# A change to a kernel

A Trainium2 kernel in Tile for eight cores. Each change is traced through the code before it is run; then its result is given, and at the end why.

## The inputs

From the reference program:

~~~python
D_MODEL = 1024
BATCH = 1
SEQ = 1024
DEPTH = 2
GRID_W = 64
CTX_LEN = 256
MIX_W = D_MODEL
N_MIXERS = 4
BR_W = MIX_W // N_MIXERS
HEAD_DIM = 64
RET_HEADS = BR_W // HEAD_DIM
SG_HEADS = BR_W // HEAD_DIM
GDN_HEADS = BR_W // HEAD_DIM
RET_CHUNK = 128
SG_CHUNK = 128
GDN_CHUNK = 64
CONV_W = 3
ROPE_BASE = 10000.0
EPS = 1e-6
SEGMENTS = (BR_W,) * 15 + (GDN_HEADS,) * 4
IN_W = 15 * BR_W + 4 * GDN_HEADS
kernel_name = 'hybrid_parallel_mixer_dit_block'
flip_time = functools.partial(jnp.flip, axis=1)
_drawn_inputs = setup_float32
def setup_float32(seed: int = 0) -> dict:
    key = jax.random.key(0)
    ks = jax.random.split(key, 18)
    def nrm(k, shape, s):
        return jax.random.normal(k, shape, jnp.float32) * s
    dt = jnp.exp(jax.random.uniform(ks[16], (DEPTH, 2, GDN_HEADS), jnp.float32,
                                    minval=math.log(1e-3), maxval=math.log(1e-1)))
    return {
        'x': nrm(ks[0], (BATCH, SEQ, D_MODEL), 1.0),
        'c': nrm(ks[1], (BATCH, D_MODEL), 1.0),
        'ctx': nrm(ks[2], (BATCH, CTX_LEN, D_MODEL), 1.0),
        'c_ctx': nrm(ks[3], (D_MODEL,), 1.0),
        'w_mod': nrm(ks[4], (DEPTH, D_MODEL, 3 * D_MODEL), 0.5 * D_MODEL ** -0.5),
        'b_mod': nrm(ks[5], (DEPTH, 3 * D_MODEL), 0.02),
        'g_pre': 1.0 + nrm(ks[6], (DEPTH, D_MODEL), 0.02),
        'g_post': 1.0 + nrm(ks[7], (DEPTH, D_MODEL), 0.02),
        'w_in': nrm(ks[8], (DEPTH, D_MODEL, IN_W), D_MODEL ** -0.5),
        'w_out': nrm(ks[9], (DEPTH, MIX_W, D_MODEL), MIX_W ** -0.5),
        'ret_norm_g': 1.0 + nrm(ks[10], (DEPTH, BR_W), 0.02),
        'sg_w': nrm(ks[11], (DEPTH, SG_HEADS, SG_CHUNK, SG_CHUNK), SG_CHUNK ** -0.5),
        'sg_b': 1.0 + nrm(ks[12], (DEPTH, SG_HEADS, SG_CHUNK), 0.1),
        'sc_conv_w': nrm(ks[13], (DEPTH, CONV_W, BR_W), CONV_W ** -0.5),
        'gdn_conv_w': nrm(ks[14], (DEPTH, CONV_W, 3 * BR_W), CONV_W ** -0.5),
        'gdn_a_log': jnp.log(jax.random.uniform(ks[15], (DEPTH, 2, GDN_HEADS), jnp.float32, minval=1.0, maxval=16.0)),
        'gdn_dt_bias': dt + jnp.log(-jnp.expm1(-dt)),
        'gdn_norm_g': 1.0 + nrm(ks[17], (DEPTH, HEAD_DIM), 0.02),
    }
def setup_float32(seed=0):
    import zlib
    import numpy as np
    out = dict(_drawn_inputs(seed))
    spreads = {}
    factors = {'g_pre': 3.583,
     'g_post': 6.805,
     'ret_norm_g': 8.0,
     'sg_b': 4.108,
     'gdn_a_log': 2.736,
     'gdn_norm_g': 8.0}
    for name, (base, spread) in spreads.items():
        noise = np.random.default_rng([zlib.crc32(name.encode()), seed]).standard_normal(out[name].shape)
        drawn = base * np.exp(spread * noise) if base else spread * noise
        out[name] = __import__('jax').numpy.asarray(drawn.astype(out[name].dtype))
    for name, factor in factors.items():
        out[name] = (out[name] * factor).astype(out[name].dtype)
    return out
def setup_inputs():
    return {k: jnp.asarray(v).astype(jnp.bfloat16) for k, v in setup_float32(0).items()}
~~~

## The kernel

This version passes the check below. Parts that the changes do not touch are left out, as marked.

~~~python
import numpy as np
import ml_dtypes
from concourse import bass, mybir
ACT = mybir.ActivationFunctionType
OP = mybir.AluOpType
AX = mybir.AxisListType
BF = mybir.dt.bfloat16
F32 = mybir.dt.float32
I32 = mybir.dt.int32
EPS = 1e-6
GROUP = [list(range(8))]
FQ = 388
CH = 10
LVL = (2, 4, 8, 16)
NBC = 13
def input_shard_spec():
    eight = ("core_a", "core_b", "hbm")
    return {
        "w_mod": (None, None, eight),
        "b_mod": (None, eight),
    }
def _tables():
    bf = ml_dtypes.bfloat16
    i = np.arange(128)
    A, B = i[:, None], i[None, :]
    cb = np.zeros((8, 128, NBC, 128), np.float32)
    cf = np.zeros((8, 128, 268), np.float32)
    inv = 10000.0 ** (-np.arange(16) / 16.0)
    for p in range(8):
        d, h = p // 4, p % 4
        le = (A <= B) if d == 0 else (A >= B)
        gt = (A > B) if d == 0 else (A < B)
        cb[p, :, 0] = le
        cb[p, :, 1] = gt
        cb[p, :, 2] = np.where(gt, 0, -1e30)
        cb[p, :, 3] = np.where(le, 0, -1e30)
        cb[p, :, 4] = np.eye(128)
        lo = lambda s: ((A // (2 * s) == B // (2 * s)) & (A // s % 2 == 1) & (B // s % 2 == 0)).astype(np.float32)
        low = lambda s: lo(s) if d == 0 else lo(s).T
        cb[p, :, 5] = low(1).T
        cb[p, :, 6] = -1.0 * le
        for n, s in enumerate(LVL):
            cb[p, :, 7 + n] = low(s).T
        cb[p, :, 11] = (A // 32 != B // 32).astype(np.float32)
        gam = 1.0 - 2.0 ** (-5.0 - h)
        df = (B - A) if d == 0 else (A - B)
        cb[p, :, 12] = np.where(le, gam ** np.maximum(df, 0).astype(np.float64), 0) * 0.125
        t = p * 128 + i
        for half, pos in ((0, t // 64), (1, t % 64)):
            ang = pos[:, None] * inv
            cf[p, :, half * 32 : half * 32 + 16] = np.cos(ang)
            cf[p, :, half * 32 + 16 : half * 32 + 32] = np.cos(ang)
            cf[p, :, 64 + half * 32 : 64 + half * 32 + 16] = -np.sin(ang)
            cf[p, :, 64 + half * 32 + 16 : 64 + half * 32 + 32] = np.sin(ang)
        cf[p, :, 128] = gam ** (127.0 - i if d == 0 else i) * 0.125
        cf[p, :, 129] = gam ** (i + 1.0 if d == 0 else 128.0 - i)
        cf[p, :, 130] = gam**128
        cf[p, :, 132:138] = 1.0
        if p == 0:
            cf[p, :, [132, 134]] = 0.0
        if p == 7:
            cf[p, :, [133, 137]] = 0.0
        cf[p, :, 140:268] = A % 32 == B % 32
    sel = np.zeros((4, 2, 128), np.float32)
    for t in range(2):
        for f in range(128):
            sel[2 * t + f // 64, t, f] = 1
    return cb.astype(bf), cf, sel.astype(bf)
def kernel(tc, ins, outs):
    nc = tc.nc
    out = outs[0]
    cbn, cfn, seln = _tables()
    cb_d = nc.inline_tensor(cbn.reshape(8 * 128, NBC * 128), name="cbtab")
    cf_d = nc.inline_tensor(cfn.reshape(8 * 128, 268), name="cftab")
    sel_d = nc.inline_tensor(seln.reshape(4, 256), name="seltab")
    pid = nc.partition_id()
    pool_cm = tc.sbuf_pool(name="sb", bufs=1)
    wk_cm = tc.sbuf_pool(name="wk", bufs=2)
    psA_cm = tc.psum_pool(name="psA", bufs=5)
    psB_cm = tc.psum_pool(name="psB", bufs=3)
    with pool_cm as P, wk_cm as W2, psA_cm as PA, psB_cm as PB:
        uid = [0]
        def sb(shape, dt=BF, tag=None, pool=None):
            uid[0] += 1
            n = tag or f"t{uid[0]}"
            return (pool or P).tile(list(shape), dt, name=f"{n}_{uid[0]}", tag=n)
        def psa(shape, dt=F32):
            uid[0] += 1
            return PA.tile(list(shape), dt, name=f"pa{uid[0]}", tag="pa")
        def psb(shape, dt=F32):
            uid[0] += 1
            return PB.tile(list(shape), dt, name=f"pb{uid[0]}", tag="pb")
        tog = [0]
        def evac(o, i):
            tog[0] ^= 1
            if tog[0]:
                nc.vector.tensor_copy(out=o, in_=i)
            else:
                nc.scalar.copy(out=o, in_=i)
        def mm(o, l, r, s, e):
            nc.tensor.matmul(o, lhsT=l, rhs=r, start=s, stop=e, skip_group_check=True)
        V, S, GP = nc.vector, nc.scalar, nc.gpsimd
        def warm(n, rhs):
            ps = psb([128, rhs.shape[-1]])
            for _ in range(n):
                mm(ps[:], ones[:], rhs, True, True)
        def tt(o, a, b, op, eng=None):
            (eng or V).tensor_tensor(out=o, in0=a, in1=b, op=op)
        def rsq(o, i, add):
            sh = list(o.shape)
            it = 3 if sh[1] > 16 else 2
            xx = W2.tile(sh, F32, name=f"rx{uid[0]}", tag=f"rx{sh[1]}", bufs=(1 if sh[1] > 100 else 2))
            t = W2.tile(sh, F32, name=f"rt{uid[0]}", tag=f"rt{sh[1]}", bufs=(1 if sh[1] > 100 else 2))
            uid[0] += 1
            V.tensor_scalar(out=xx[:], in0=i, scalar1=add, scalar2=None, op0=OP.add)
            V.tensor_scalar(out=t[:].bitcast(I32), in0=xx[:].bitcast(I32), scalar1=1, scalar2=None, op0=OP.arith_shift_right)
            V.tensor_scalar(out=o.bitcast(I32), in0=t[:].bitcast(I32), scalar1=-1.0, scalar2=float(0x5F3759DF), op0=OP.mult, op1=OP.add)
            for _ in range(it):
                tt(t[:], o, o, OP.mult)
                V.scalar_tensor_tensor(out=t[:], in0=t[:], scalar=-0.5, in1=xx[:], op0=OP.mult, op1=OP.mult)
                V.scalar_tensor_tensor(out=o, in0=t[:], scalar=1.5, in1=o, op0=OP.add, op1=OP.mult)
        epst = sb([128, 2], F32)
        V.memset(epst[:, 0:1], EPS)
        V.memset(epst[:, 1:2], 1024.0 * EPS)
        def rsqs(o, i, scale, e):
            np_ = list(o.shape)[0]
            S.activation(out=o, in_=i, func=ACT.Sqrt, scale=scale, bias=epst[0:np_, e : e + 1])
            V.reciprocal(out=o, in_=o)
        wm = [None, None]
        wmv = ins["w_mod"].rearrange("l (k p) c -> l p k c", p=128)
        win = ins["w_in"].rearrange("l (k p) c -> l p k c", p=128)
        wov = ins["w_out"].rearrange("l (k p) c -> l p k c", p=128)
        cb = sb([128, NBC, 128])
        cbr = cb_d[bass.ds(pid * 128, 128), :]
        pc = sb([54, 128])
        pv = sb([54, 128])
        q = nc.scalar
        q.dma_start(out=pc[0:8, :], in_=ins["c"][0].rearrange("(a b) -> a b", b=128))
        q.dma_start(out=pc[8:16, :], in_=ins["c_ctx"].rearrange("(a b) -> a b", b=128))
        q.dma_start(out=cb[:, 4, :], in_=cbr[:, 512:640])
        q.dma_start(out=pc[16:22, :], in_=ins["b_mod"].rearrange("l (a b) -> (l a) b", b=128))
        wm[0] = sb([128, 8, 384], tag="LM")
        nc.sync.dma_start(out=wm[0][:], in_=wmv[0])
        q = nc.sync
        q.dma_start(out=pc[22:38, :], in_=ins["g_pre"].rearrange("l (a b) -> (l a) b", b=128))
        q.dma_start(out=pc[38:54, :], in_=ins["g_post"].rearrange("l (a b) -> (l a) b", b=128))
        x_tm = sb([128, 1024], tag="KT")
        nc.sync.dma_start(out=x_tm[:], in_=ins["x"][0][bass.ds(pid * 128, 128), :])
        c_tm = sb([38, 1024], tag="XTt")
        cin = ins["ctx"][0]
        for c in range(2):
            nc.sync.dma_start(out=c_tm[c * 16 : c * 16 + 16, :], in_=cin[bass.ds(pid * 16 + c * 128, 16), :])
        nx_, pv_ = (pid + 1) % 8, (pid + 7) % 8
        nc.sync.dma_start(out=c_tm[32:33, :], in_=ins["x"][0][bass.ds(pv_ * 128 + 127, 1), :])
        nc.sync.dma_start(out=c_tm[33:34, :], in_=ins["x"][0][bass.ds(nx_ * 128, 1), :])
        for c in range(2):
            lo_ = pv_ * 16 + 15 if c == 0 else pid * 16 + 127
            hi_ = pid * 16 + 16 if c == 0 else nx_ * 16 + 128
            nc.sync.dma_start(out=c_tm[34 + 2 * c : 35 + 2 * c, :], in_=cin[bass.ds(lo_, 1), :])
            nc.sync.dma_start(out=c_tm[35 + 2 * c : 36 + 2 * c, :], in_=cin[bass.ds(hi_, 1), :])
        cf = sb([128, 268], F32)
        nc.sync.dma_start(out=cf[:], in_=cf_d[bass.ds(pid * 128, 128), :])
        q.dma_start(out=pv[16:52, :], in_=ins["gdn_conv_w"].rearrange("l w (a b) -> (l w a) b", b=128))
        q.dma_start(out=pv[4:16, :], in_=ins["sc_conv_w"].rearrange("l w (a b) -> (l w a) b", b=128))
        q.dma_start(out=pv[0:4, :], in_=ins["ret_norm_g"].rearrange("l (a b) -> (l a) b", b=128))
        for j in range(2):
            q.dma_start(out=pv[52:54, j * 64 : j * 64 + 64], in_=ins["gdn_norm_g"][:, :])
        bc = sb([128, 4, 8])
        q.dma_start(
            out=bc[:, 0:2, :],
            in_=ins["gdn_a_log"].rearrange("l d h -> (l d h)").unsqueeze(0).to_broadcast([128, 16]).rearrange("p (l f) -> p l f", l=2),
        )
        q.dma_start(
            out=bc[:, 2:4, :],
            in_=ins["gdn_dt_bias"].rearrange("l d h -> (l d h)").unsqueeze(0).to_broadcast([128, 16]).rearrange("p (l f) -> p l f", l=2),
        )
        sel = sb([4, 2, 128])
        sgb = sb([4, 2, 128])
        wA, wB, wC, wO, sgw = [None] * 2, [None] * 2, [None] * 2, [None] * 2, [None] * 2
        def gate(dst, src):
            S.copy(out=dst, in_=src)
        def load_A(l, g=None, g1=None):
            wA[l] = sb([128, 8, 768], tag="wA")
            if l == 0:
                nc.sync.dma_start(out=wA[l][:, 0:4], in_=win[l][:, 0:4, 0:768])
            if g is not None:
                gate(wA[l][0:1, 4, 0:1], g())
            elif g1 is not None:
                gate(wA[l][0:1, :, :].rearrange("p (a b) f -> p a b f", a=2)[:, :, 0, 0], g1.to_broadcast([1, 2]))
            if l:
                nc.sync.dma_start(out=wA[l][:, 0:4], in_=win[l][:, 0:4, 0:768])
            nc.sync.dma_start(out=wA[l][:, 4:8], in_=win[l][:, 4:8, 0:768])
        def load_B(l):
            wB[l] = sb([128, 8, 784], tag="wB")
            for k in range(0, 8, 2):
                nc.sync.dma_start(out=wB[l][:, k : k + 2, 0:768], in_=win[l][:, k : k + 2, 2816:3584])
            nc.sync.dma_start(out=wB[l][:, :, 768:784], in_=win[l][:, :, 3840:3856])
        CG = ((512, 1280, 512), (0, 768, 512), (2048, 3584, 256), (1024, 1792, 512), (1536, 2304, 512))
        def load_C(l, groups, g=None):
            if 0 in groups:
                wC[l] = sb([128, 8, 2304], tag="wC")
                sgw[l] = sb([128, 4, 128], tag="sgw")
            for n in groups:
                o, c0, w = CG[n]
                if g is not None:
                    gate(wC[l][0:1, 0, o : o + 1], g)
                nc.sync.dma_start(out=wC[l][:, :, o : o + w], in_=win[l][:, :, c0 : c0 + w])
                if n == 0:
                    nc.sync.dma_start(out=sgw[l][:], in_=ins["sg_w"][l].rearrange("h i j -> i h j"))
        def load_O(l, g=None):
            wO[l] = sb([128, 8, 1024], tag="wO")
            if g is not None:
                gate(wO[l][0:1, :, :].rearrange("p (a b) f -> p a b f", a=4)[:, :, 0, 0], g.to_broadcast([1, 4]))
            for k in range(0, 8, 2):
                nc.sync.dma_start(out=wO[l][:, k : k + 2], in_=wov[l][:, k : k + 2])
        ID = cb[:, 4]
        ones = sb([128, 128])
# ... lines 218 to 220 left out
        PC = sb([128, 54], F32)
# ... lines 222 to 224 left out
        S.activation(out=ct1[:], in_=PC[:, 0:16], func=ACT.Tanh, scale=0.5)
# ... lines 226 to 228 left out
        GS, SH, GG = [None] * 2, [None] * 2, [None] * 2
        mas = [None, None]
        def modulation(l):
# ... lines 232 to 237 left out
            ma = sb([128, 8, 6], F32)
            with tc.collective(replica_groups=GROUP, shared_outs=[ma[:]], sems=1) as cc:
                (r,) = cc.sems
                inc = cc.remote_dma_broadcast_einops(ma[:], ms[:].rearrange("p j v -> p (j v)"), remote_sem=r, repeat="R p f -> S p R f")
                cc.wait_inc(r, inc, acquire=[ma[:]])
            mas[l] = ma
            mo = sb([128, 2, 24], F32)
# ... lines 245 to 256 left out
            GS[l], SH[l], GG[l] = gs, mo, gg
            return ma
        XN = []
        ss0 = sb([128, 2], F32)
# ... lines 261 to 272 left out
        for a in ((0, 512), (640, NBC * 128)):
            nc.sync.dma_start(out=cb[:].rearrange("p a b -> p (a b)")[:, a[0] : a[1]], in_=cbr[:, a[0] : a[1]])
        load_B(0)
        q = nc.sync
        wm[1] = sb([128, 8, 384], tag="QKT")
        nc.sync.dma_start(out=wm[1][:], in_=wmv[1])
        load_C(0, (0, 1))
        xc_tm = sb([128, 256])
        for g in range(4):
            for c in range(2):
                q.dma_start(
                    out=xc_tm[g * 32 + c * 16 : g * 32 + c * 16 + 16, :],
                    in_=cin[bass.ds(pid * 16 + c * 128, 16), g * 256 : g * 256 + 256],
                )
        q.dma_start(out=sel[:].rearrange("p a b -> p (a b)"), in_=sel_d[:, :])
# ... lines 288 to 290 left out
        PV = sb([128, 54], F32)
# ... lines 292 to 294 left out
        S.activation(out=neas[:], in_=bc[:, 0:2, :], func=ACT.Exp)
# ... lines 296 to 301 left out
        def diag_g(l, eng):
            for n in range(18):
                (eng or (V, GP)[n % 2]).tensor_scalar(out=dgv[:, n, :], in0=ID, scalar1=(PV1 if l else PV)[:, 16 + 18 * l + n : 17 + 18 * l + n], scalar2=None, op0=OP.mult)
        def diag_s(l, eng, g):
            PS = sb([128, 12], F32, tag="PS")
            gate(PS[0:1, :], g.to_broadcast([1, 12]))
            eng.tensor_copy(out=PS[:], in_=PV[:, 4:16])
            for n in range(6):
                eng.tensor_scalar(out=dsv[:, n, :], in0=ID, scalar1=PS[:, 6 * l + n : 6 * l + n + 1], scalar2=None, op0=OP.mult)
        def gate_rows(l):
# ... lines 312 to 324 left out
            if l == 0:
# ... lines 326 to 329 left out
                S.copy(out=gb[:, 1024:1280], in_=ps[:].rearrange("p k f -> p (k f)"))
            return gb
        hE = sb([128, 10, 8, 6])
        GP.memset(hE[:], 0.0)
# ... lines 334 to 341 left out
        AB = sb([128, 8, FQ])
        OB = sb([128, 8, 128])
        OC = sb([128, 2, 128])
        def layer(l):
            last = l == 1
            gs, mo, gg = GS[l], SH[l], GG[l]
            nea = neas[:, l, :]
# ... lines 349 to 389 left out
            if l == 1:
# ... lines 391 to 397 left out
                V.tensor_copy(out=edc[:, :, :, 1], in_=hxc[:, :, :, 15])
                with tc.collective(replica_groups=GROUP, shared_outs=[hE[:, 1:9]], sems=1) as cc:
                    (r,) = cc.sems
                    inc = cc.remote_dma_broadcast_einops(hE[:, 1:9], ed[:], remote_sem=r, repeat="R p k t -> S p R k t")
                    cc.wait_inc(r, inc, acquire=[hE[:, 1:9]])
            for k in range(8):
                if k % 2 == 0:
# ... lines 405 to 425 left out
            if l == 1:
                lo = hE[:, bass.ds(pid, 1)]
                hi = hE[:, bass.ds(pid + 2, 1)]
                GP.tensor_copy(out=hT[:, :, 0:1], in_=lo[:, 0, :, 1:2])
                GP.tensor_copy(out=hc[:, :, :, 0], in_=lo[:, 0, :, 2:6].rearrange("p k (c t) -> p k c t", c=2)[:, :, :, 1])
# ... lines 431 to 435 left out
            AC = sb([32, 8, FQ], tag="G2")
            yT = sb([128, 8, 160], tag="yT")
            Wd = 130 if last else 166
            z4 = sb([128, 4, 166], tag="z4")
            gu = sb([128, 2, 166], tag="gu")
# ... lines 441 to 447 left out
            def pop(n=1):
                for _ in range(n):
                    if todo:
                        todo.pop(0)()
            def proj(c0, done):
                hold = []
                def half_(t):
                    if t == 0:
                        hold.append(psb([128, 2, Wd]))
                    ps = hold[0]
                    for k in range(8):
                        mm(ps[:, t, :], wC[l][:, k, c0 + t * 128 : c0 + t * 128 + 128], hT[:, k, 0:Wd], k == 0, k == 7)
                    if t == 1:
                        done(ps)
                todo.append(lambda: half_(0))
                todo.append(lambda: half_(1))
            def toks(ap):
                return ap[:, :, 1:129], ap[:, :, 130:166].rearrange("p n (c t) -> p n c t", c=2)[:, :, :, 1:17]
            def silu_to(dst):
                return lambda ps: S.activation(out=dst[:, :, 0:Wd], in_=ps[:], func=ACT.Silu)
            def values(n, np_, lh):
                vp = psb([np_, 256])
                for k in range(8):
                    mm(vp[:], lh(k), wC[l][:, k, 512:768], k == 0, k == 7)
                gv = sb([np_, 256], F32, tag=f"gv{n}")
                S.activation(out=gv[:], in_=vp[:], func=ACT.Gelu_apprx_tanh)
# ... lines 474 to 481 left out
                if n == 1:
                    vx = sb([128, 2, 256], tag="vx")
                    with tc.collective(replica_groups=GROUP, shared_outs=[vx[:]], sems=1) as cc:
                        (r,) = cc.sems
                        inc = cc.remote_dma_broadcast_einops(vx[:], vn[:], remote_sem=r, repeat="R (c p) f -> S (R p) c f", sizes={"c": 2})
                        cc.wait_inc(r, inc, acquire=[vx[:]])
                    vns[2] = vx
            def sg_weights():
                sp = psb([128, 4, 128], BF)
                for h in range(4):
                    nc.tensor.transpose(sp[:, h], sgw[l][:, h], ID)
                S.copy(out=sgT[:], in_=sp[:])
            def sg_tokens():
                gzl, _ = toks(gz[:])
                sp = psb([128, 2, 128])
                for t in range(2):
                    mm(sp[:, t], sel[:, t], sgb[:, l], True, False)
                    for j in range(2):
                        h = 2 * t + j
                        mm(sp[j * 64 : j * 64 + 64, t], vns[0][:, h * 64 : h * 64 + 64], sgT[:, h], False, True)
                tt(yT[:, 2:4, 0:128], sp[:], gzl, OP.mult)
            def sg_context():
                _, gzc = toks(gz[:])
                sgS = sb([128, 4, 16], tag="sgS")
                GP.tensor_copy(out=sgS[:], in_=sgT[:, :, bass.ds(pid * 16, 16)])
                sbS = sb([4, 16], tag="sbS")
                GP.tensor_copy(out=sbS[:], in_=sgb[:, l, bass.ds(pid * 16, 16)])
                sp = psb([128, 2, 2, 16])
                for t in range(2):
# ... lines 511 to 517 left out
            def conv():
                bzl, bzc = toks(bz[:])
                cvp = psb([128, 2, 166])
                for t in range(2):
                    for i in range(3):
                        mm(cvp[:, t, 1 : Wd - 1], dsv[:, i * 2 + t, :], ch[:, t, i : i + Wd - 2], i == 0, i == 2)
                tt(yT[:, 4:6, 0:128], cvp[:, :, 1:129], bzl, OP.mult)
                if not last:
                    cvc = cvp[:, :, 130:166].rearrange("p n (c t) -> p n c t", c=2)[:, :, :, 1:17]
                    tt(yT[:, 4:6, 128:160].rearrange("p n (c t) -> p n c t", c=2), cvc, bzc, OP.mult)
            todo.append(lambda: values(0, 128, hl))
            if not last:
                todo.append(lambda: values(1, 32, lambda k: hx[:, k]))
            proj(256, lambda ps: S.activation(out=gu[:, :, 0:Wd], in_=ps[:], func=ACT.Gelu_apprx_tanh))
            proj(0, silu_to(z4[:, 0:2]))
            proj(2048, silu_to(z4[:, 2:4]))
            def gz_done(ps):
                silu_to(gz)(ps)
                tt(gz[:, :, 0:Wd], gz[:, :, 0:Wd], gu[:, :, 0:Wd], OP.mult, GP)
# ... lines 537 to 573 left out
            def center(dst, src, n, np_):
                v4 = src.rearrange("p (h f) -> p h f", f=64)
                V.tensor_reduce(out=vm[0:np_, n], in_=v4, axis=AX.X, op=OP.add)
                V.tensor_scalar(out=vm[0:np_, n], in0=vm[0:np_, n], scalar1=-1.0 / 64, scalar2=None, op0=OP.mult)
                tt(dst[:, 0:4, 256:320], v4, vm[0:np_, n].unsqueeze(2).to_broadcast([np_, 4, 64]), OP.add)
            half = lambda t, a, b, m: t[:, :, 0:384].rearrange("p s (q m f) -> p s q m f", q=3, m=2)[:, a:b, :, m, :]
            center(AB, rv[:], 0, 128)
            V.tensor_copy(out=half(AB, 4, 8, 0), in_=half(AB, 0, 4, 0))
            xa = sb([128, 2, 8], F32, tag="xa")
            GP.memset(xa[:], 0.0)
# ... lines 584 to 611 left out
            def gproj(g):
                gp_ = psa([128, 2, 166])
                for t in range(2):
                    for k in range(8):
                        mm(gp_[:, t, :], wB[l][:, k, (g * 2 + t) * 128 : (g * 2 + t) * 128 + 128], hT[:, k, :], k == 0, k == 7)
                evac(pg[:, g * 2 : g * 2 + 2, :], gp_[:])
            def gconv(g):
                cp = psa([128, 2, 164])
                for t in range(2):
                    for i in range(3):
                        mm(cp[:, t, :], dgv[:, i * 6 + g * 2 + t, :], pg[:, g * 2 + t, i : i + 164], i == 0, i == 2)
                th = sb([128, 2, 164], F32, tag="X")
                S.activation(out=th[:], in_=cp[:], func=ACT.Tanh, scale=0.5)
                V.scalar_tensor_tensor(out=sg6[:, g * 2 : g * 2 + 2, 0:164], in0=th[:], scalar=1.0, in1=cp[:], op0=OP.add, op1=OP.mult)
                GP.tensor_copy(
                    out=sgc[:, g * 2 : g * 2 + 2].rearrange("p g (c t) -> p g c t", c=2),
                    in_=sg6[:, g * 2 : g * 2 + 2, 130:166].rearrange("p g (c t) -> p g c t", c=2)[:, :, :, 0:16],
                )
# ... lines 630 to 662 left out
            center(AC, cv[:], 1, 32)
            V.tensor_copy(out=half(AC, 4, 8, 0), in_=half(AC, 0, 4, 0))
            gtok(2, 0)
            gtok(2, 1)
# ... lines 667 to 670 left out
            for n, (np_, dst) in enumerate(((128, AB), (32, AC))):
                tm = tms[n]
                for a in range(2):
# ... lines 674 to 678 left out
                    )
                V.tensor_copy(out=half(dst, 4, 8, 1)[:, :, 0:2], in_=half(dst, 0, 4, 1)[:, :, 0:2])
            RB = sb([128, CH, FQ], tag="RB")
            with tc.collective(replica_groups=GROUP, shared_outs=[RB[:]], sems=2) as cc:
                r1, r2 = cc.sems
                i1 = cc.remote_dma_broadcast_einops(RB[:, 2:10], AB[:], remote_sem=r1, rearrange="R p S f -> S p R f")
                i2 = cc.remote_dma_broadcast_einops(
                    RB[:, 0:2], AC[:], remote_sem=r2, rearrange="R (c p) S f -> S (R p) c f", sizes={"c": 2}
                )
                cc.wait_inc(r1, i1, acquire=[RB[:, 2:10]])
                cc.wait_inc(r2, i2, acquire=[RB[:, 0:2]])
            if l == 0:
                modulation(1)
            gb = gate_rows(l)
            pop(9 if last else 6)
            if l == 0:
                load_C(0, (2, 3, 4), RB[0:1, 2, 0:1])
# ... lines 696 to 706 left out
            KB = sb([128, CH, 64], tag="KB")
            tt(KB[:], RB[:, :, 192:256], bcol(nbe[:]), OP.mult)
            batches = [(0, 4), (4, 7), (7, 10)]
            QKT = sb([128, CH, 3, 128], tag="QKT")
            def rb_transposes(n):
                for a, b in ((0, 5), (5, 10)):
                    tp = psa([128, b - a, 128], BF)
                    for c in range(a, b):
                        nc.tensor.transpose(tp[:, c - a, :], RB[:, c, n * 128 : n * 128 + 128], ID)
                    evac(QKT[:, a:b, n], tp[:])
# ... lines 717 to 723 left out
            ET = sb([128, CH, 128], tag="ET")
            UI, NUI = cb[:, 0], cb[:, 6]
            def decay(a, b):
                nb = b - a
                pe = psa([128, nb, 128])
                mm(pe[:], ID, cb[:, 3].unsqueeze(1).to_broadcast([128, nb, 128]), True, False)
                for q in range(2):
                    mm(pe[:], NUI, ghl[:, q, a:b].unsqueeze(2).to_broadcast([128, nb, 128]), False, False)
                for c in range(a, b):
                    for q in range(2):
                        mm(pe[:, c - a], ghl[:, q, c : c + 1].to_broadcast([128, 128]), UI, False, q == 1)
                S.activation(out=ET[:, a:b], in_=pe[:], func=ACT.Exp)
            decay(*batches[0])
            KBT = sb([128, CH, 128], tag="E")
# ... lines 738 to 747 left out
            QS = sb([128, CH, 128], tag="QS")
            KT = sb([128, CH, 128], tag="KT")
            VB = sb([128, CH, 128], tag="VB")
            LT = sb([128, CH, 128], tag="LT")
            L = sb([128, CH, 128], tag="L")
            LM = sb([128, 4, CH, 128], tag="LM")
            X = sb([128, CH, 128], tag="X")
            XTt = sb([128, CH, 128], tag="XTt")
            PR = sb([128, CH, 128], tag="PR")
            PG = sb([128, CH, 128], tag="PG")
            kg = lambda c: QKT[64:128, c, 1, :]
            bcm = lambda m, nb: cb[:, m].unsqueeze(1).to_broadcast([128, nb, 128])
            for a, b in batches:
                nb = b - a
                sl = slice(a, b)
                kk = psa([128, nb, 128])
                for c in range(a, b):
# ... lines 765 to 772 left out
            tt(KT[:, :, 64:128], RB[:, :, 192:256], bcol(eg[:, 1]), OP.mult, GP)
            tt(QS[:, :, 64:128], RB[:, :, 64:128], bcol(eg[:, 0]), OP.mult, GP)
            V.tensor_scalar(out=KT[:, :, 0:64], in0=RB[:, :, 128:192], scalar1=cf[:, 128:129], scalar2=None, op0=OP.mult)
            V.tensor_scalar(out=QS[:, :, 0:64], in0=RB[:, :, 0:64], scalar1=cf[:, 129:130], scalar2=None, op0=OP.mult)
            if l == 0:
                gate(PV1[0:1, 0:1], LM[0:1, 3, CH - 1, 0:1])
                V.tensor_copy(out=PV1[:], in_=PV[:])
                diag_g(1, GP)
            diag_s(l, GP, LM[0:1, 3, CH - 1, 0:1])
            pop(1)
            for a, b in batches:
                lp = psa([128, b - a, 128], BF)
                for c in range(a, b):
                    nc.tensor.transpose(lp[:, c - a], XTt[:, c], ID)
                S.copy(out=X[:, a:b], in_=lp[:])
            pop(1)
            U = sb([128, CH, 128], tag="E")
            for n in range(4):
                for a, b in batches:
                    nb = b - a
                    sl = slice(a, b)
                    pu = psa([128, nb, 128])
                    for c in range(a, b):
                        mm(pu[:, c - a], LM[:, n, c], X[:, c], True, True)
                    tt(U[:, sl], pu[:], bcm(4, nb), OP.add)
                if n == 1:
                    for a, b in batches:
                        lp = psa([128, b - a, 128], BF)
                        for c in range(a, b):
                            nc.tensor.transpose(lp[:, c - a], LT[:, c], ID)
                        evac(L[:, a:b], lp[:])
                elif n == 2:
                    rb_transposes(0)
                else:
                    pop(1)
                for a, b in batches:
                    nb = b - a
                    sl = slice(a, b)
                    if n < 3:
                        px = psa([128, nb, 128])
                        for c in range(a, b):
                            mm(px[:, c - a], XTt[:, c], U[:, c], True, True)
                        S.copy(out=X[:, sl], in_=px[:])
                    px = psa([128, nb, 128])
                    for c in range(a, b):
                        mm(px[:, c - a], U[:, c], XTt[:, c], True, True)
                    if a == 0:
                        V.tensor_copy(out=XTt[:, sl], in_=px[:])
                    else:
                        S.copy(out=XTt[:, sl], in_=px[:])
            s0 = sb([128, CH, 128], tag="E")
            NN = sb([128, CH, 128], tag="LM")
            UW = sb([128, CH, 128], tag="LO")
            for a, b in batches:
                nb = b - a
                sl = slice(a, b)
                ps = psa([128, nb, 128])
                for c in range(a, b):
                    mm(ps[:, c - a], XTt[:, c], VB[:, c], True, True)
                S.copy(out=s0[:, sl], in_=ps[:])
                ps = psa([128, nb, 128])
                for c in range(a, b):
                    mm(ps[:, c - a], L[:, c], XTt[:, c], True, True)
                tt(NN[:, sl], ps[:], bcm(11, nb), OP.mult)
            def pairs(w, a, b):
                nb = b - a
                sl = slice(a, b)
                p = psa([128, nb, 128])
                r0 = 64 * w
                for c in range(a, b):
                    mm(p[:, c - a], QKT[r0 : r0 + 64, c, 1, :], QKT[r0 : r0 + 64, c, 0, :], True, True)
                if w == 0:
                    tt(PR[:, sl], p[:], bcm(12, nb), OP.mult)
                else:
                    tt(PG[:, sl], p[:], ET[:, sl], OP.mult)
            for it in range(3):
                for a, b in batches:
                    sl = slice(a, b)
                    src = s0 if it == 0 else UW
                    ps = psa([128, b - a, 128])
                    pe_add = b == CH
                    if pe_add:
                        mm(ps[:], ID, s0[:, sl], True, False)
                    for c in range(a, b):
                        mm(ps[:, c - a], NN[:, c], src[:, c], not pe_add, True)
                    if pe_add:
                        S.copy(out=UW[:, sl], in_=ps[:])
                    else:
                        tt(UW[:, sl], ps[:], s0[:, sl], OP.add)
                if it < 2:
                    pop(1)
            for a, b in ((0, 5), (5, 10)):
                ps = psa([128, b - a, 64])
                for c in range(a, b):
                    mm(ps[64:128, c - a, :], UW[:, c, 64:128], KT[:, c, 64:128], True, True)
                S.copy(out=Wn[64:128, a:b, 64:128], in_=ps[64:128])
            BB = sb([128, CH, 64], tag="BB")
            for a, b in ((0, 5), (5, 10)):
                ps = psa([128, b - a, 64])
                for c in range(a, b):
                    mm(ps[0:64, c - a, :], KT[:, c, 0:64], RB[:, c, 256:320], True, True)
                    mm(ps[64:128, c - a, :], KT[:, c, 64:128], UW[:, c, 0:64], True, True)
                V.tensor_copy(out=BB[:, a:b], in_=ps[:])
            for a, b in batches:
                pairs(1, a, b)
            def reads(a, b):
                ps = psa([128, b - a, 128])
                for c in range(a, b):
                    mm(ps[:, c - a, :], QS[:, c, :], ID, True, False)
                    mm(ps[64:128, c - a, :], UW[:, c, 64:128], PG[:, c], False, True)
                S.copy(out=QKT[:, a:b, 2, :], in_=ps[:])
            side = [lambda: pairs(0, *batches[0]), lambda: reads(*batches[0]), lambda: pairs(0, *batches[1]), lambda: reads(*batches[1])]
            side += [lambda: pairs(0, *batches[2]), lambda: reads(*batches[2])]
            d = pid // 4
            for n in range(CH):
                m = (1 - 2 * n) if n < 2 else (11 - 2 * n)
                ix = d * m + n
                ps = psa([128, 64])
                mm(ps[:], ID, BB[:, bass.ds(ix, 1), :], True, False)
                mm(ps[:], Wn[:, bass.ds(ix, 1), :], Sc[:, n], False, True)
                if n < CH - 1:
                    V.scalar_tensor_tensor(
                        out=Sc[:, n + 1, :], in0=Sc[:, n, :], scalar=cC[:, bass.ds(ix, 1)], in1=ps[:], op0=OP.mult, op1=OP.add
                    )
                GP.tensor_copy(out=S2[0:64, bass.ds(ix, 1), 0:64], in_=Sc[0:64, n : n + 1, :])
                GP.tensor_copy(out=S2[64:128, bass.ds(ix, 1), 64:128], in_=Sc[64:128, n : n + 1, :])
                if side:
                    side.pop(0)()
                else:
                    pop(1)
            for a, b in ((2, 6), (6, 10), (0, 2)):
                if last and a == 0:
                    continue
                ps = psa([128, b - a, 128])
                for c in range(a, b):
                    mm(ps[:, c - a, 0:64], PR[:, c], RB[:, c, 256:320], True, False)
                    mm(ps[:, c - a, 64:128], PG[:, c], UW[:, c, 0:64], False, False)
                    mm(ps[:, c - a, :], QKT[:, c, 2, :], S2[:, c], False, True)
                evac(OC[:] if a == 0 else OB[:, a - 2 : b - 2], ps[:])
            OL = sb([128, 8, 128], tag="OL")
            OX = sb([32, 8, 128], tag="OX")
            with tc.collective(replica_groups=GROUP, shared_outs=[OL[:], OX[:]], sems=2) as cc:
                r1, r2 = cc.sems
                i1 = cc.remote_dma_broadcast_einops(OL[:], OB[:], remote_sem=r1, rearrange="R p S f -> S p R f")
                if not last:
                    i2 = cc.remote_dma_broadcast_einops(
                        OX[:], OC[:], remote_sem=r2, rearrange="R (S p) c f -> S (c p) R f", sizes={"c": 2, "S": 8}
                    )
                cc.wait_inc(r1, i1, acquire=[OL[:]])
                if not last:
                    cc.wait_inc(r2, i2, acquire=[OX[:]])
            pop(99)
            if not last:
                sg_context()
                load_C(1, (0, 1, 2, 3, 4))
            dm = sb([1, 1], F32, tag="dm")
            gate(dm[:], OB[0:1, 0, 0:1])
            S.activation(out=dm[:], in_=epst[0:1, 0:1], func=ACT.Sqrt)
            zl, zc = toks(z4[:])
            og = sb([128, 1280], F32, tag="G2")
            oj = sb([128, 1280], tag="PR")
            os2 = sb([128, 3], F32, tag="os2")
            def finish(n, np_, src):
                os_ = sb([np_, 8, 64], tag=("KT", "os1")[n])
                osf = os_[:].rearrange("p g f -> p (g f)")
                tt(osf, src[:, 0:4].rearrange("p h f -> p (h f)"), src[:, 4:8].rearrange("p h f -> p (h f)"), OP.add, (V, GP)[n])
                if n == 0:
                    warm(10, osf)
                o2 = sb([np_, 8, 64], F32, tag=("VB", "o21")[n])
                S.activation(out=o2[:].rearrange("p g f -> p (g f)"), in_=osf, func=ACT.Square)
                sv = sb([np_, 8], F32, tag=f"sv{n}")
                V.tensor_reduce(out=sv[:], in_=o2[:], axis=AX.X, op=OP.add)
                rsqs(sv[:], sv[:], 1.0 / 64, 0)
                yn = sb([np_, 2, 4, 64], tag=f"yn{n}")
                tt(
                    yn[:].rearrange("p m h f -> p h m f"),
                    os_[:].rearrange("p (h m) f -> p h m f", m=2),
                    sv[:].rearrange("p (h m) -> p h m", m=2).unsqueeze(3).to_broadcast([np_, 4, 2, 64]),
                    OP.mult,
                    (V, GP)[n],
                )
                yp = psa([128, 4, np_], BF)
                for m in range(2):
                    for t in range(2):
                        nc.tensor.transpose(yp[:, m * 2 + t, :], yn[:, m, 2 * t : 2 * t + 2, :].rearrange("p h f -> p (h f)"), ID[0:np_, 0:np_])
                for m in range(2):
                    for t in range(2):
                        kt = t if m == 0 else 6 + t
                        gsc = PV[:, 2 * l + t : 2 * l + t + 1] if m == 0 else PV[:, 52 + l : 53 + l]
                        o_, i_, z_ = (
                            (yT[:, kt, 0:128], yp[:, m * 2 + t, :], zl[:, 2 * m + t])
                            if n == 0
                            else (
                                yT[:, kt, 128:160].rearrange("p (c t) -> p c t", c=2),
                                yp[:, m * 2 + t, :].rearrange("p (c t) -> p c t", c=2),
                                zc[:, 2 * m + t],
                            )
                        )
                        V.scalar_tensor_tensor(out=o_, in0=i_, scalar=gsc, in1=z_, op0=OP.mult, op1=OP.mult)
            finish(0, 128, OL)
            kord = (2, 3, 4, 5, 0, 1, 6, 7)
            for a in range(2):
                sl = slice(a * 512, a * 512 + 512)
                ps = psa([128, 512])
                for n, k in enumerate(kord):
                    mm(ps[:], yT[:, k, 0:128], wO[l][:, k, sl], n == 0, n == 7)
                S.activation(out=oj[:, sl], in_=ps[:], func=ACT.Square, accum_out=os2[:, a : a + 1])
                tt(og[:, sl], ps[:], gb[:, sl], OP.mult)
            tt(os2[:, 0:1], os2[:, 0:1], os2[:, 1:2], OP.add)
            rp = sb([128, 1], F32, tag="rp")
            rsqs(rp[:], os2[:, 0:1], 1.0, 1)
            if last:
                fin = sb([128, 1024], tag="VB")
            dst = fin if last else Xf
            for a in range(2):
                sl = slice(a * 512, a * 512 + 512)
                V.scalar_tensor_tensor(out=dst[:, sl], in0=og[:, sl], scalar=rp[:, 0:1], in1=Xf[:, sl], op0=OP.mult, op1=OP.add)
            if last:
                return fin
            finish(1, 32, OX)
            sl = slice(1024, 1280)
            ps = psa([128, 256])
            for g in range(4):
                for k in range(8):
                    mm(ps[32 * g : 32 * g + 32, :], yT[:, k, 128:160], wO[l][:, k, g * 256 : g * 256 + 256], k == 0, k == 7)
            S.activation(out=oj[:, sl], in_=ps[:], func=ACT.Square, accum_out=os2[:, 2:3])
            tt(og[:, sl], ps[:], gb[:, sl], OP.mult)
            cps = psa([128, 1])
            mm(cps[:], cf[:, 140:268], os2[:, 2:3], True, True)
            warm(5, oj[:, 512:1024])
            rpc = sb([128, 1], F32, tag="rpc")
            rsqs(rpc[:], cps[:], 1.0, 1)
            V.scalar_tensor_tensor(out=Xcf[:], in0=og[:, sl], scalar=rpc[:, 0:1], in1=xc_tm[:], op0=OP.mult, op1=OP.add)
            return None
        with tc.manual_schedule(engines={mybir.EngineType.PE}):
            layer(0)
            fin = layer(1)
        allo = sb([128, 8, 1024], tag="wC")
        with tc.collective(replica_groups=GROUP, shared_outs=[allo[:]], sems=1) as cc:
            (r,) = cc.sems
            inc = cc.remote_dma_broadcast_einops(allo[:], fin[:], remote_sem=r, repeat="R p f -> S p R f")
            cc.wait_inc(r, inc, acquire=[allo[:]])
        nc.sync.dma_start(out=out[0].rearrange("(r p) f -> p r f", p=128), in_=allo[:])
~~~

## The check

Each version is built for the chip and then run in the instruction-level simulator with its race detector on. The run must end, and the outputs must be finite and agree with the reference within bounds. A version can fail by a data race, a semaphore race, a deadlock, NaN or inf, wrong values, a read of memory that it has not written, or a refusal by the build. The simulator fills memory that was never written with NaN and refuses most reads of bytes that still belong to an earlier tile. Tile gives a tile its slot at its first write; tiles of one tag take their slots in the order in which the code first writes them, while other ready work may be reordered; a deadlock over slots is found when the kernel is built. The race detector takes semaphore waits and drains, with what follows from them, as order. Queue order serves between TensorE's matmuls and transposes, except in the row-tile case below; on another engine it does not order a compute instruction's write after an earlier compute instruction's read, whatever the distance. It also counts as data races, when nothing orders them, two engines on one PSUM bank and 32-partition quadrant, reads included; two matmuls from different row tiles of one tiling mode into one bank and quadrant; and two Pool instructions in which different Q7 cores both read or both write the same 16 partitions, the cores being counted from each operand's start partition. A wait on an engine's compute instruction covers its earlier compute instructions. Most reads of SBUF or PSUM bytes last written under another tensor's name are refused, padding included.

## Change 1, to the kernel above

~~~diff
--- before.py
+++ after.py
@@ -1,5 +1,7 @@
 import numpy as np
 import ml_dtypes
+from concourse.libnrt import PhysicalAddress
+from concourse.replica_groups import get_dma_mask_from_physical, logical_to_physical_core_id
 from concourse import bass, mybir
 ACT = mybir.ActivationFunctionType
 OP = mybir.AluOpType
@@ -1007,9 +1009,33 @@
         with tc.manual_schedule(engines={mybir.EngineType.PE}):
             layer(0)
             fin = layer(1)
-        allo = sb([128, 8, 1024], tag="wC")
-        with tc.collective(replica_groups=GROUP, shared_outs=[allo[:]], sems=1) as cc:
-            (r,) = cc.sems
-            inc = cc.remote_dma_broadcast_einops(allo[:], fin[:], remote_sem=r, repeat="R p f -> S p R f")
-            cc.wait_inc(r, inc, acquire=[allo[:]])
-        nc.sync.dma_start(out=out[0].rearrange("(r p) f -> p r f", p=128), in_=allo[:])
+        wx = sb([128, 2, 8, 512], tag="wC")
+        allo = [wx[:, 0], wx[:, 1]]
+        half = (slice(0, 512), slice(512, 1024))
+        with tc.collective(replica_groups=GROUP, shared_outs=[t_[:] for t_ in allo], sems=2) as cc:
+            for arm in tc.SwitchCoreId([mybir.EngineType.Pool], n=128):
+                root = logical_to_physical_core_id(arm.logical - arm.logical % 8, arm.node_id_4)
+                to = PhysicalAddress.from_phys(root)
+                here = int(arm) % 128
+                mask = get_dma_mask_from_physical(here, root)
+                rank = arm.logical % 8
+                for a in range(2):
+                    cc.remote_dma(
+                        allo[a][:, rank, :],
+                        fin[:, half[a]],
+                        remote_sem=cc.sems[a],
+                        pid=to.pnc,
+                        routing_id=to.rid,
+                        dma_engine_mask=mask,
+                    )
+                if rank == 0:
+                    base = arm.logical
+                    for a in range(2):
+                        tot = sum(
+                            get_dma_mask_from_physical(logical_to_physical_core_id(base + r, arm.node_id_4), root).bit_count()
+                            for r in range(8)
+                        )
+                        cc.wait_inc(cc.sems[a], tot, acquire=[allo[a][:]])
+        ov = out[0].rearrange("(r p) f -> p r f", p=128)
+        nc.sync.dma_start(out=ov[:, :, half[0]], in_=allo[0][:])
+        nc.scalar.dma_start(out=ov[:, :, half[1]], in_=allo[1][:])
~~~

### Trace

1. The diff, hunk by hunk.
 - Imports: adds `PhysicalAddress`, `get_dma_mask_from_physical` and `logical_to_physical_core_id`. No memory is touched.
 - The tile: `allo` [128, 8, 1024] becomes `wx` [128, 2, 8, 512], same tag `wC`; `allo` is now a list of two views, and `half` a pair of slices.
 - The collective: `shared_outs` is two views and there are two semaphores. The broadcast becomes `tc.SwitchCoreId` on Pool, with two `cc.remote_dma` per arm to one `root`, and a `cc.wait_inc` only under `if rank == 0`.
 - The output: one DMA becomes two, on `nc.sync` and `nc.scalar`, each reading one `allo` view.

2. Space and slot. `wx` takes 2·8·512·2 = 16384 bytes per partition, as `allo` did (8·1024·2). The `wC` slot was sized by `wC[l]`, 8·2304·2 = 36864 bytes, with bufs=1. Nothing grows. The slot's previous owner is `wC[1]`, loaded on every core by `load_C(1, (0, 1, 2, 3, 4))`. Its printed readers are `proj` and `values`, whose work is queued in `todo`; `pop(99)` empties that list before layer 1 returns. The tenancy change is therefore after those readers in program order, and Tile tracks the release.

3. Names. Does the kernel-level `half` disturb `layer`? `layer` assigns its own `half = lambda t, a, b, m: ...`, which is local to it, and both layers have been traced before the new assignment. `base + r` uses the generator's own `r`. No clash arises.

4. Shapes and operands. `allo[a][:, rank, :]` is [128, 512]; `fin[:, half[a]]` is [128, 512]; both are BF, since `fin = sb([128, 1024], tag="VB")` takes the default dtype. Each side starts at partition 0 and spans 128 partitions, with 1024-byte runs. For a=0, rank=0 the destination is bytes 0 to 1023 of `wx`; for a=0, rank=7 it is 7168 to 8191; for a=1, rank=7 it is 15360 to 16383. The sixteen destination blocks on a root are disjoint, so arrivals cannot overwrite one another.

5. Values on the root. Rank r sends its 128 token rows, columns 0–511 and then 512–1023. The output view `(r p) f -> p r f` puts row r·128+p at [p, r], and `ov[:, :, half[a]]` takes the matching columns. With all eight ranks arrived, core 0 would hold the same output as before the change.

6. Semaphore count on the root. Does the total match what arrives? Each sender uses `mask = get_dma_mask_from_physical(here, root)` with `here` its own physical number, and the root sums `bit_count()` over the physical numbers of `base + 0` to `base + 7` with the same `root`. Per half, eight transfers raise `cc.sems[a]`, the two halves using separate semaphores. The Trainium skill's DMA page says that a completion counts the participating engines and that two transfers in flight sharing one semaphore allow partial counts to mislead. Here the wait needs the full sum over all senders, so no partial set can meet it, provided one increment arrives per mask bit. How `cc.remote_dma` counts is not printed, so that proviso remains a builder matter and carries no finding.

7. The root's read. `wait_inc(..., acquire=[allo[a][:]])` stands before both output DMAs in program order and names exactly the bytes each of them reads. Tile therefore orders sync's DMA after the first acquire and scalar's after the second. The two DMAs write disjoint column halves of `out`, so their being on different queues does no harm.

8. The other seven ranks. Take rank 3 of the first group. Its arm computes `root` = the physical core of logical 0, and issues two `remote_dma` calls with `pid=to.pnc`, so both land in core 0's `wx` at rank index 3. `if rank == 0` is false, so it calls no `wait_inc` and acquires nothing.

9. Who writes `wx` on rank 3? The removed code had each core run `remote_dma_broadcast_einops(allo[:], fin[:], ..., repeat="R p f -> S p R f")`, so every S received eight blocks, and every core ran the wait. In the new code all eight ranks send to one address only. Rank 1, rank 3 and rank 7 receive zero bytes in either half. No local instruction writes `wx` either: it has no memset, no copy and no DMA into it among the printed lines after its creation, and the function ends there.

10. Do the non-root cores still read it? The lines `nc.sync.dma_start(out=ov[:, :, half[0]], in_=allo[0][:])` and `nc.scalar.dma_start(out=ov[:, :, half[1]], in_=allo[1][:])` sit outside the `for arm` loop and outside any condition on the rank. Every core executes both. On rank 3 the first reads bytes 0 to 8191 of the slot and the second bytes 8192 to 16383.

11. What lies there? The slot starts with the 36864 bytes of `wC[1]`, last written by the weight loads of `load_C(1, ...)`. The low 16384 bytes belong to that earlier tile's contents under the name `wC`, and nothing wrote them under `wx`. The check refuses most reads of bytes last written under another tensor's name. Could the declaration in `shared_outs` count as a write? It names the destinations that peers may write; on rank 3 no peer write and no acquire happens, so nothing in the printed code supplies data. This suspicion does not close.

12. Could only the root's output matter, making the other reads harmless? Comparing only core 0 would spare the values, but not the read itself, since it is an instruction on each of seven cores. If the read were tolerated, those cores would emit weights as outputs, finite but wrong.

13. Hang or race instead? Non-root arms have no `wait_inc`, and the root's counts are fed by all eight. The sources `fin` are not overwritten after the sends. Neither reading gives an earlier failure.

14. Weighing. The root's path looks sound. The fault is the pair of unconditional output DMAs on the seven cores whose `wx` receives nothing; it needs no particular schedule and is met at the first such DMA. Wrong values on those cores rank second, should the read be allowed. The forecast is a refused read of bytes that still hold the earlier `wC` tile.

Verdict before the run: it reads memory that it has not written, or goes out of bounds (chance of passing: 22 in 100).

### Result

The version read memory that it had not written, or went out of bounds.

~~~text
concourse.bass_interp.WorkerFailure: Worker process crashed during simulation: 2 (exit code 1), 3 (exit code 1)
Worker 2 raised RuntimeError: Attempt to read data for sbuf tensor wC_506_3008 (id: 247) accessed memory that's potentially conflicting with
- wC_267_1626 (line 88, id: 143)
(The other workers' errors are in this exception's `raised`, and on stderr.)
~~~

## Why change 1 failed

Another version passed the same check. Against the failing version:

~~~diff
--- before.py
+++ after.py
@@ -972,6 +972,11 @@
                         )
                         V.scalar_tensor_tensor(out=o_, in0=i_, scalar=gsc, in1=z_, op0=OP.mult, op1=OP.mult)
             finish(0, 128, OL)
+            if last:
+                wx = sb([128, 2, 8, 512], tag="wC")
+                allo = [wx[:, 0], wx[:, 1]]
+                for a in range(2):
+                    nc.gpsimd.memset(allo[a].rearrange("p r f -> p (r f)").bitcast(I32), 0)
             kord = (2, 3, 4, 5, 0, 1, 6, 7)
             for a in range(2):
                 sl = slice(a * 512, a * 512 + 512)
@@ -990,7 +995,7 @@
                 sl = slice(a * 512, a * 512 + 512)
                 V.scalar_tensor_tensor(out=dst[:, sl], in0=og[:, sl], scalar=rp[:, 0:1], in1=Xf[:, sl], op0=OP.mult, op1=OP.add)
             if last:
-                return fin
+                return fin, allo
             finish(1, 32, OX)
             sl = slice(1024, 1280)
             ps = psa([128, 256])
@@ -1008,9 +1013,7 @@
             return None
         with tc.manual_schedule(engines={mybir.EngineType.PE}):
             layer(0)
-            fin = layer(1)
-        wx = sb([128, 2, 8, 512], tag="wC")
-        allo = [wx[:, 0], wx[:, 1]]
+            fin, allo = layer(1)
         half = (slice(0, 512), slice(512, 1024))
         with tc.collective(replica_groups=GROUP, shared_outs=[t_[:] for t_ in allo], sems=2) as cc:
             for arm in tc.SwitchCoreId([mybir.EngineType.Pool], n=128):
~~~

The message says the read of `wC_506_3008` met bytes that still belong to `wC_267_1626`; by tag and order these are likely `wx` and `wC[1]`, and the reader one of the two output DMAs.

Every arm sends both halves to `root`, the group's rank 0. The removed `repeat="R p f -> S p R f"` push had filled `allo` on all eight cores. Now ranks 1 to 7 receive nothing, and no local line writes `wx`. Yet `nc.sync.dma_start(out=ov[:, :, half[0]], in_=allo[0][:])` and the `nc.scalar` one stand after the join and run on every core. By a settled fact, `cc.wait_inc` executes nothing and the join pads the other arms, so ranks 1 to 7 do not hang: they read the slot where `load_C(1, ...)` put weights. The checker refuses bytes last written under another tensor's name.

The repair's `nc.gpsimd.memset(allo[a]...bitcast(I32), 0)` writes both halves on each core, 2048 words per partition each. It gives the bytes an owner but no result: ranks 1 to 7 then write zeros out. As full copies on all cores passed earlier, and zeros on seven pass too, those outputs are not what is compared. On a chip stale weights there would likely be equally unused, so this is the checker's objection (not run).

The trace in hindsight. Right, by the right cause: steps 9 to 11 decide it, as the seven other ranks receive 0 bytes and still run both output DMAs. Step 14's "Wrong values on those cores rank second" is false as a second failure: the passing version writes zeros from those seven cores and passes. Step 12's "finite but wrong" is true of the bytes those cores would write, but they would not fail the check. Steps 8 and 13 leave out that the join pads the other arms up to the largest count; their conclusion of no hang stands. The numbers recount: 16384 bytes for `wx`, 36864 for `wC[l]`, sixteen disjoint 1024-byte blocks. The result settles step 11's doubt: for the check that refuses such reads, naming a buffer in `shared_outs` does not count as a write. Step 6's proviso on counts rested on the builder; the passing version keeps those lines.

To carry over. When an all-core broadcast becomes a gather to one root, check each unconditional later read of the destination on the cores that no longer receive, and find who writes those bytes under that name.
